# A change to a kernel

A Trainium2 kernel in Tile. Each change is traced through the code before it is run; then its result is given, and at the end why.

## The inputs

From the reference program:

~~~python
D_MODEL = 1024
BATCH = 1
SEQ = 1024
DEPTH = 2
HEAD_DIM = 64
N_GROUPS = 4
GROUP_WIDTH = D_MODEL // N_GROUPS
N_GROUP_HEADS = GROUP_WIDTH // HEAD_DIM
N_IN_SLICES = 13
D_IN = N_IN_SLICES * GROUP_WIDTH
D_FF = 4 * D_MODEL
CONV_WIDTH = 4
RG_LRU_C = 8.0
RET_CHUNK = 128
HGRN_CHUNK = 64
SB_BLOCK = 128
ROPE_BASE = 10000.0
LN_EPS = 1e-5
NORM_EPS = 1e-6
GATE_FLOOR = 1e-30
DEEPNORM_ALPHA = (2 * DEPTH) ** 0.25
DEEPNORM_BETA = (8 * DEPTH) ** -0.25
kernel_name = "hybrid_rglru_retention_stickbreak_hgrn2"
_drawn_inputs = setup_inputs
def setup_inputs(seed: int = 0) -> dict:
    key = jax.random.key(seed)
    ks = jax.random.split(key, 24)
    f32 = jnp.float32
    nrm = lambda k, shape, s: jax.random.normal(k, shape, f32) * s
    lam_u = jax.random.uniform(ks[10], (DEPTH, GROUP_WIDTH), f32, minval=0.9, maxval=0.999)
    lam_p = lam_u ** (1.0 / RG_LRU_C)
    return {
        "x": jax.random.normal(ks[0], (BATCH, SEQ, D_MODEL), f32),
        "ln_in_g": 1.0 + nrm(ks[1], (D_MODEL,), 0.02),
        "ln_in_b": nrm(ks[2], (D_MODEL,), 0.02),
        "w_in": nrm(ks[3], (DEPTH, D_MODEL, D_IN), D_MODEL ** -0.5),
        "conv_w": nrm(ks[4], (DEPTH, CONV_WIDTH, GROUP_WIDTH), CONV_WIDTH ** -0.5),
        "conv_b": nrm(ks[5], (DEPTH, GROUP_WIDTH), 0.02),
        "rg_wa": nrm(ks[6], (DEPTH, N_GROUP_HEADS, HEAD_DIM, HEAD_DIM), HEAD_DIM ** -0.5),
        "rg_ba": nrm(ks[7], (DEPTH, N_GROUP_HEADS, HEAD_DIM), 0.1),
        "rg_wx": nrm(ks[8], (DEPTH, N_GROUP_HEADS, HEAD_DIM, HEAD_DIM), HEAD_DIM ** -0.5),
        "rg_bx": nrm(ks[9], (DEPTH, N_GROUP_HEADS, HEAD_DIM), 0.1),
        "rg_lambda": jnp.log(lam_p) - jnp.log1p(-lam_p),
        "ret_norm_g": 1.0 + nrm(ks[11], (DEPTH, GROUP_WIDTH), 0.02),
        "hgrn_lb_logits": nrm(ks[12], (DEPTH, GROUP_WIDTH), 0.5),
        "hgrn_norm_g": 1.0 + nrm(ks[13], (DEPTH, GROUP_WIDTH), 0.02),
        "w_out": nrm(ks[14], (DEPTH, D_MODEL, D_MODEL), D_MODEL ** -0.5 * DEEPNORM_BETA),
        "ln1_g": 1.0 + nrm(ks[15], (DEPTH, D_MODEL), 0.02),
        "ln1_b": nrm(ks[16], (DEPTH, D_MODEL), 0.02),
        "w_up": nrm(ks[17], (DEPTH, D_MODEL, D_FF), D_MODEL ** -0.5),
        "w_down": nrm(ks[18], (DEPTH, D_FF, D_MODEL), D_FF ** -0.5 * DEEPNORM_BETA),
        "ln2_g": 1.0 + nrm(ks[19], (DEPTH, D_MODEL), 0.02),
        "ln2_b": nrm(ks[20], (DEPTH, D_MODEL), 0.02),
    }
def setup_inputs(seed=0):
    import zlib
    import numpy as np
    out = dict(_drawn_inputs(seed))
    spreads = {}
    factors = {'conv_b': 3.026, 'rg_ba': 8.0, 'rg_bx': 8.0, 'ret_norm_g': 8.0, 'hgrn_norm_g': 8.0}
    for name, (base, spread) in spreads.items():
        noise = np.random.default_rng([zlib.crc32(name.encode()), seed]).standard_normal(out[name].shape)
        drawn = base * np.exp(spread * noise) if base else spread * noise
        out[name] = __import__('jax').numpy.asarray(drawn.astype(out[name].dtype))
    for name, factor in factors.items():
        out[name] = (out[name] * factor).astype(out[name].dtype)
    return out
~~~

## The kernel

This version passes the check below.

~~~python
from contextlib import ExitStack, nullcontext
import numpy as np
import concourse.bass as bass
import concourse.tile as tile
from concourse import mybir
from concourse._compat import with_exitstack
F32 = mybir.dt.float32
F32R = mybir.dt.float32r
BF16 = mybir.dt.bfloat16
U8 = mybir.dt.uint8
I32 = mybir.dt.int32
AF = mybir.ActivationFunctionType
ALU = mybir.AluOpType
AX = mybir.AxisListType
P = 128
S = 1024
DM = 1024
DEPTH = 2
KT = DM // P
NT = S // P
GW = 256
NH = 4
DH = 64
DFF = 4096
LN_EPS = 1e-5
NORM_EPS = 1e-6
GATE_FLOOR = 1e-30
ALPHA = (2 * DEPTH) ** 0.25
LEVELS = (1, 2, 4, 8, 16, 32)
NRAW, NW, NM, NZ = 2, 5, 11, 12
NPG, NPS, NPT, NPO = 3, 2, 2, 1
(A_X, A_G, R_Q, R_K, R_V, R_G, S_Q, S_K, S_V, D_Q, D_F, D_V, D_G) = range(13)
R_CW, R_CB, R_BA, R_BX, R_LAM, R_RG, R_HG, R_LB, N_ROWS = 0, 16, 20, 24, 28, 32, 36, 40, 44
@with_exitstack
def trunk_kernel(ctx, tc, x, ln_in_g, ln_in_b, w_in, conv_w, conv_b, rg_wa, rg_ba, rg_wx, rg_bx, rg_lambda,
                 ret_norm_g, hgrn_lb_logits, hgrn_norm_g, w_out, ln1_g, ln1_b, w_up, w_down, ln2_g, ln2_b,
                 c_ident, c_neg16, c_lmask, c_diag, c_decay, c_rot, c_gam, out, dbg=None):
    nc = tc.nc
    V, A, T = nc.vector, nc.scalar, nc.tensor
    cpool = ctx.enter_context(tc.tile_pool(name="const", bufs=1))
    big = ctx.enter_context(tc.tile_pool(name="big", bufs=1))
    mid = ctx.enter_context(tc.tile_pool(name="mid", bufs=1))
    sm = ctx.enter_context(tc.tile_pool(name="small", bufs=8))
    pg = ctx.enter_context(tc.tile_pool(name="pg", bufs=NPG, space=bass.MemoryType.PSUM))
    pm = ctx.enter_context(tc.tile_pool(name="pm", bufs=1, space=bass.MemoryType.PSUM))
    dpool = ctx.enter_context(tc.tile_pool(name="spill", bufs=1, space=bass.MemoryType.DRAM))
    RES1, RES2 = nc.gpsimd, nc.gpsimd
    def t_act(dt, shape, nm):
        return big.tile(shape, dt, tag="act", name=nm, bufs=8)
    def t_raw(nm):
        return big.tile([P, 1024], F32, tag="wraw", name=nm, bufs=NRAW)
    def t_w(nm):
        return big.tile([P, 1024], F32R, tag="w", name=nm, bufs=2 * NW)
    def t_z(shape, nm, dt=F32):
        return big.tile(shape, dt, tag="z", name=nm, bufs=NZ)
    def t_u(dt, shape, nm):
        return big.tile(shape, dt, tag="u", name=nm, bufs=4)
    def t_m(shape, nm):
        return mid.tile(shape, F32, tag="m", name=nm, bufs=NM)
    def t_s(shape, nm):
        return sm.tile(shape, F32, tag="s", name=nm, bufs=10)
    def p_g():
        return pg.tile([P, 512], F32, tag="g", name="pg")
    def p_s():
        return pm.tile([P, 512], F32, tag="s", name="ps", bufs=NPS)
    def p_t():
        return pm.tile([P, 512], F32, tag="t", name="pt", bufs=NPT)
    def p_o():
        return pm.tile([P, 512], F32, tag="o", name="po", bufs=NPO)
    def weave(*gens):
        gens = list(gens)
        while gens:
            gens = [g for g in gens if next(g, g) is not g]
    def boost():
        return tc.high_priority()
    K = {}
    K["eps"] = cpool.tile([P, 1], F32, name="eps")
    V.memset(K["eps"], LN_EPS)
    A.activation(t_s([P, 1], "warm"), K["eps"], AF.Sqrt)
    def bcast_rows(vec):
        t = t_z([P, DM], "lnp")
        nc.sync.dma_start(out=t, in_=vec.rearrange("(o d) -> o d", o=1).to_broadcast([P, DM]))
        return t
    def rsqrt_small(var, scale, eps, n, nm):
        ve = t_s([P, n], nm + "ve")
        V.tensor_scalar(out=ve, in0=var, scalar1=scale, scalar2=eps, op0=ALU.mult, op1=ALU.add)
        r, t = t_s([P, n], nm + "r"), t_s([P, n], nm + "t")
        V.tensor_scalar(out=r.bitcast(I32), in0=ve.bitcast(I32), scalar1=1, scalar2=None, op0=ALU.logical_shift_right)
        V.tensor_scalar(out=r.bitcast(I32), in0=r.bitcast(I32), scalar1=-1.0, scalar2=float(0x5F3759DF),
                        op0=ALU.mult, op1=ALU.add)
        for _ in range(3):
            V.tensor_tensor(out=t, in0=r, in1=r, op=ALU.mult)
            V.scalar_tensor_tensor(out=t, in0=t, scalar=-0.5, in1=ve, op0=ALU.mult, op1=ALU.mult)
            V.scalar_tensor_tensor(out=r, in0=t, scalar=1.5, in1=r, op0=ALU.add, op1=ALU.mult)
        return r
    def ln_stats(zs):
        n = len(zs)
        st, mv = t_s([P, n, 2, 6], "lnst"), t_s([P, n, 2], "lnmv")
        for i, z in enumerate(zs):
            for j in range(2):
                V.bn_stats(out=st[:, i, j, :], in_=z[:, 512 * j:512 * j + 512])
            V.bn_aggr(out=mv[:, i, :], in_=st[:, i].rearrange("p a b -> p (a b)"))
        var = mv[:, :, 1]
        ve, r, t = t_s([P, n], "lnve"), t_s([P, n], "lnr"), t_s([P, n], "lnt")
        A.activation(r, var, AF.Sqrt, bias=K["eps"])
        V.tensor_scalar(out=ve, in0=var, scalar1=LN_EPS, scalar2=-0.5, op0=ALU.add, op1=ALU.mult)
        V.reciprocal(out=r, in_=r)
        V.tensor_tensor(out=t, in0=r, in1=r, op=ALU.mult)
        V.tensor_tensor(out=t, in0=t, in1=ve, op=ALU.mult)
        V.scalar_tensor_tensor(out=r, in0=t, scalar=1.5, in1=r, op0=ALU.add, op1=ALU.mult)
        return mv[:, :, 0], r
    def ln_unit(zs):
        mean, r = ln_stats(zs)
        for i, z in enumerate(zs):
            V.tensor_scalar(out=z, in0=z, scalar1=mean[:, i:i + 1], scalar2=r[:, i:i + 1], op0=ALU.subtract,
                            op1=ALU.mult)
    def ln_full(z, gb, bb, dst):
        mean, r = ln_stats([z])
        for i in range(2):
            c = slice(512 * i, 512 * i + 512)
            V.scalar_tensor_tensor(out=z[:, c], in0=z[:, c], scalar=mean, in1=gb[:, c], op0=ALU.subtract, op1=ALU.mult)
            V.scalar_tensor_tensor(out=z[:, c], in0=z[:, c], scalar=r, in1=bb[:, c], op0=ALU.mult, op1=ALU.add)
            nc.sync.dma_start(out=dst[:, c], in_=z[:, c])
    class Act:
        def __init__(self, nm):
            self.hi = [[None] * 2 for _ in range(2)]
            self.lo = [[None] * 2 for _ in range(2)]
            self.nm = nm
        def alloc(self, half, g):
            if self.hi[half][g] is None:
                self.hi[half][g] = t_act(F32R, [P, 4, 512], f"{self.nm}h{half}{g}")
                self.lo[half][g] = t_act(F32R, [P, 4, 512], f"{self.nm}l{half}{g}")
            return self.hi[half][g], self.lo[half][g]
        def get(self, which, kt, half):
            return (self.hi if which == 0 else self.lo)[half][kt // 4][:, kt % 4, :]
    def to_act(act, zs, pr, which, hi_on_act):
        half, o = pr // 2, (pr % 2) * 2 * P
        lc = K["lnc"]
        for g in range(4):
            pt = p_t().rearrange("p (k c) -> p k c", k=2)
            h32 = t_m([P, 2, 2 * P], "h32")
            for j in range(2):
                k = 2 * g + j
                for i in range(2):
                    T.transpose(pt[:, j, i * P:(i + 1) * P], zs[i][:, k * P:(k + 1) * P], ident)
                c = 16 * which + k
                A.activation(h32[:, j, :], pt[:, j, :], AF.Identity, scale=lc[:, c:c + 1], bias=lc[:, c + 8:c + 9])
            hi, lo = act.alloc(half, g // 2)
            ks = slice(2 * (g % 2), 2 * (g % 2) + 2)
            hs, ls = hi[:, ks, o:o + 2 * P], lo[:, ks, o:o + 2 * P]
            if hi_on_act:
                A.activation(hs, h32, AF.Copy)
            else:
                V.tensor_copy(hs, h32)
            V.tensor_tensor(out=ls, in0=h32, in1=hs.bitcast(F32), op=ALU.subtract)
    def split_w(raw, nm):
        hi, lo = t_w(nm + "h"), t_w(nm + "l")
        with boost():
            A.activation(hi, raw, AF.Copy)
            V.tensor_tensor(out=lo, in0=raw, in1=hi.bitcast(F32), op=ALU.subtract)
        return hi, lo
    def load_cols(w, cols, nm):
        parts = []
        for g in range(2):
            raw = t_raw(nm)
            rv = raw.rearrange("p (k c) -> p k c", k=4)
            o = 0
            for c0, n in cols:
                nc.sync.dma_start(out=rv[:, :, o:o + n],
                                  in_=w[512 * g:512 * g + 512, c0:c0 + n].rearrange("(k p) c -> p k c", p=P))
                o += n
            hi, lo = [t.rearrange("p (k c) -> p k c", k=4) for t in split_w(raw, nm)]
            parts += [(hi[:, k, :], lo[:, k, :]) for k in range(4)]
        return parts
    def load_rows(w, r0, nm):
        raw = t_raw(nm)
        nc.sync.dma_start(out=raw, in_=w[r0:r0 + P, :])
        return split_w(raw, nm)
    def mm3(ps, pairs):
        n = len(pairs)
        for i, ((ah, al), (bh, bl)) in enumerate(pairs):
            T.matmul(ps, ah, bh, start=(i == 0), stop=False)
            T.matmul(ps, ah, bl, start=False, stop=False)
            T.matmul(ps, al, bh, start=False, stop=(i == n - 1))
    def gemm_cm(w, mt, act, half):
        ps = p_g()
        c = slice(mt * P, mt * P + P)
        mm3(ps, [((w[k][0][:, c], w[k][1][:, c]), (act.get(0, k, half), act.get(1, k, half))) for k in range(KT)])
        return ps
    def gemm_tm(ps, w, act, nt):
        half, t = nt // 4, slice((nt % 4) * P, (nt % 4) * P + P)
        mm3(ps, [((act.get(0, k, half)[:, t], act.get(1, k, half)[:, t]), w[k])
                 for k in range(KT)])
    def gemm_tm_pair(w, act, pr):
        ps = p_g().rearrange("p (t c) -> p t c", t=2)
        for i in range(2):
            gemm_tm(ps[:, i, :], w, act, 2 * pr + i)
        return ps
    def rows_to_cols(col, rows):
        n = rows.shape[0]
        pt = p_t()
        T.transpose(pt[:, :n], rows, ident[:n, :n])
        V.tensor_copy(col, pt[:, :n])
    def load_ln_params():
        rows = t_m([16 * 4, P], "lnrow")
        for i, ap in enumerate((ln_in_g, ln_in_b, ln1_g[0], ln1_b[0], ln2_g[0], ln2_b[0], ln1_g[1], ln1_b[1])):
            nc.scalar.dma_start(out=rows[8 * i:8 * i + 8, :], in_=ap.rearrange("(k p) -> k p", p=P))
        K["lnc"] = cpool.tile([P, 64], F32, name="lnc")
        rows_to_cols(K["lnc"], rows)
    def load_params():
        rows = t_m([N_ROWS, P], "prow")
        for r0, ap in ((R_CW, conv_w.rearrange("l w (k p) -> (l w k) p", p=P)),
                       (R_CB, conv_b.rearrange("l (k p) -> (l k) p", p=P)),
                       (R_BA, rg_ba.rearrange("l (k h) j -> (l k) (h j)", h=2)),
                       (R_BX, rg_bx.rearrange("l (k h) j -> (l k) (h j)", h=2)),
                       (R_LAM, rg_lambda.rearrange("l (k p) -> (l k) p", p=P)),
                       (R_RG, ret_norm_g.rearrange("l (k p) -> (l k) p", p=P)),
                       (R_HG, hgrn_norm_g.rearrange("l (k p) -> (l k) p", p=P)),
                       (R_LB, hgrn_lb_logits.rearrange("l (k p) -> (l k) p", p=P))):
            nc.scalar.dma_start(out=rows[r0:r0 + ap.shape[0], :], in_=ap)
        col = cpool.tile([P, N_ROWS], F32, name="pcol")
        rows_to_cols(col, rows)
        lam = col[:, R_LAM:R_LAM + 4]
        cf = cpool.tile([P, 2, 4], F32, name="cf")
        e = t_s([P, 4], "e")
        A.activation(e, lam, AF.Abs)
        A.activation(e, e, AF.Exp, scale=-1.0)
        V.tensor_scalar(out=e, in0=e, scalar1=1.0, scalar2=None, op0=ALU.add)
        A.activation(e, e, AF.Ln)
        V.scalar_tensor_tensor(out=e, in0=lam, scalar=0.0, in1=e, op0=ALU.min, op1=ALU.subtract)
        V.tensor_scalar(out=cf[:, 0, :], in0=e, scalar1=8.0, scalar2=0.0, op0=ALU.mult, op1=ALU.min)
        V.tensor_scalar(out=cf[:, 1, :], in0=cf[:, 0, :], scalar1=-1.0, scalar2=None, op0=ALU.mult)
        lg = col[:, R_LB:R_LB + 4].rearrange("p (l k) -> p l k", l=2)
        mx = t_s([P, 2], "mx")
        V.tensor_tensor(out=mx, in0=lg[:, 0, :], in1=lg[:, 1, :], op=ALU.max)
        ex = t_s([P, 2, 2], "ex")
        for l in range(2):
            V.tensor_tensor(out=ex[:, l, :], in0=lg[:, l, :], in1=mx, op=ALU.subtract)
        A.activation(ex, ex, AF.Exp)
        sme = t_s([P, 2], "sme")
        V.tensor_tensor(out=sme, in0=ex[:, 0, :], in1=ex[:, 1, :], op=ALU.add)
        V.reciprocal(out=sme, in_=sme)
        for l in range(2):
            V.tensor_tensor(out=ex[:, l, :], in0=ex[:, l, :], in1=sme, op=ALU.mult)
        lb = cpool.tile([P, 2, 2, 2], F32, name="lb")
        V.tensor_tensor(out=lb[:, 0, 0, :], in0=ex[:, 0, :], in1=ex[:, 0, :], op=ALU.subtract)
        V.tensor_tensor(out=lb[:, 0, 1, :], in0=ex[:, 0, :], in1=ex[:, 1, :], op=ALU.add)
        V.tensor_tensor(out=lb[:, 0, 1, :], in0=lb[:, 0, 1, :], in1=ex[:, 0, :], op=ALU.subtract)
        V.tensor_scalar(out=lb[:, 1], in0=lb[:, 0], scalar1=-1.0, scalar2=1.0, op0=ALU.mult, op1=ALU.add)
        return col, cf, lb
    def seg(s, kt=None):
        return [(s * GW, GW)] if kt is None else [(s * GW + kt * P, P)]
    def mixer_d(l, act, wv):
        sg, lbc = K["col"], K["lb"]
        vt = [t_z([P, 8, 2, DH], f"dv{h}") for h in range(2)]
        gt = [t_z([P, 8, 2, DH], f"dg{h}") for h in range(2)]
        def proj_qf(hp):
            w = load_cols(w_in[l], seg(D_Q, hp) + seg(D_F, hp), "wd")
            q, k, f = [], [], []
            oml, lb_ = lbc[:, 1, l, hp:hp + 1], lbc[:, 0, l, hp:hp + 1]
            for half in range(2):
                pq = gemm_cm(w, 0, act, half)
                qt = t_m([P, 512], "dq")
                A.activation(qt, pq, AF.Copy)
                pf = gemm_cm(w, 1, act, half)
                kt_, ft = t_m([P, 512], "dk"), t_m([P, 512], "df")
                A.activation(kt_, pf, AF.Sigmoid, scale=-1.0)
                A.activation(ft, pf, AF.Sigmoid)
                V.tensor_scalar(out=kt_, in0=kt_, scalar1=oml, scalar2=None, op0=ALU.mult)
                V.tensor_scalar(out=ft, in0=ft, scalar1=oml, scalar2=lb_, op0=ALU.mult, op1=ALU.add)
                V.tensor_scalar(out=ft, in0=ft, scalar1=GATE_FLOOR, scalar2=1.0, op0=ALU.max, op1=ALU.min)
                q.append(qt), k.append(kt_), f.append(ft)
            return q, k, f
        def spread(dst, ps, pr, fn):
            pv = ps.rearrange("p t (hp h e) -> p t hp h e", hp=2, h=2)
            c0 = 4 * (pr % 2)
            dv = dst[pr // 2][:, c0:c0 + 4].rearrange("p (t par) hp e -> p t par hp e", par=2)
            for par in range(2):
                for h in range(2):
                    fn(dv[DH * h:DH * h + DH, :, par], pv[DH * par:DH * par + DH, :, :, h, :])
        def proj_v():
            w = wv or load_cols(w_in[l], seg(D_V), "wd")
            for pr in range(4):
                spread(vt, gemm_tm_pair(w, act, pr), pr, lambda d, s_: A.activation(d, s_, AF.Copy))
        def silu(d, s_):
            A.activation(d, s_, AF.Sigmoid)
            V.tensor_tensor(out=d, in0=s_, in1=d, op=ALU.mult)
        def proj_g():
            w = load_cols(w_in[l], seg(D_G), "wd")
            for pr in range(4):
                spread(gt, gemm_tm_pair(w, act, pr), pr, silu)
        def unit(hp, half, q, k, f, state):
            at = t_m([P, 8, DH], "dat")
            t64 = t_s([P, 8], "dt64")
            v = vt[half][:, :, hp, :]
            hr = [slice(0, DH), slice(DH, P)]
            def pairs():
                for c in range(8):
                    for h in range(2):
                        yield c, hr[h], slice(c * DH, (c + 1) * DH)
            def scores():
                ps = p_s().rearrange("p (c t) -> p c t", c=8)
                for c, r, cs in pairs():
                    T.matmul(ps[r, c, :], k[r, cs], q[r, cs], start=True, stop=True)
                return ps
            ps = scores()
            V.tensor_tensor(out=at, in0=ps, in1=K["diag"].unsqueeze(1).to_broadcast([P, 8, DH]), op=ALU.mult)
            V.tensor_tensor(out=q, in0=q, in1=f, op=ALU.mult)
            yield
            tot = f
            for i, m in enumerate(LEVELS):
                ps = scores()
                V.copy_predicated(at, K["lmask"][:, i, :].unsqueeze(1).to_broadcast([P, 8, DH]), ps)
                n = 512 // (2 * m)
                tv = tot.rearrange("p (n two) -> p n two", two=2)
                qv = q.rearrange("p (n two m) -> p n two m", two=2, m=m)
                kv = k.rearrange("p (n two m) -> p n two m", two=2, m=m)
                V.tensor_tensor(out=qv[:, :, 1, :], in0=qv[:, :, 1, :],
                                in1=tv[:, :, 0:1].to_broadcast([P, n, m]), op=ALU.mult)
                V.tensor_tensor(out=kv[:, :, 0, :], in0=kv[:, :, 0, :],
                                in1=tv[:, :, 1:2].to_broadcast([P, n, m]), op=ALU.mult)
                tot = f[:, :n] if n > 8 else t64
                V.tensor_tensor(out=tot, in0=tv[:, :, 0], in1=tv[:, :, 1], op=ALU.mult)
                yield
            pt = p_t().rearrange("p (c d) -> p c d", c=8)
            for c, r, cs in pairs():
                T.matmul(pt[r, c, :], k[r, cs], ident[r, r], start=True, stop=True)
            km = k.rearrange("p (c d) -> p c d", c=8)
            A.activation(km, pt, AF.Copy)
            yield
            pk = p_t().rearrange("p (c e) -> p c e", c=8)
            for c, r, cs in pairs():
                T.matmul(pk[r, c, :], km[r, c, :], v[r, c, :], start=True, stop=True)
            st = f.rearrange("p (c e) -> p c e", c=8)
            if half == 0:
                V.memset(st[:, 0, :], 0.0)
                s_out = sm.tile([P, DH], F32, tag="dso", name="dso", bufs=2)
                state.append(s_out)
            else:
                V.tensor_copy(st[:, 0, :], state[0])
                s_out = None
            for c in range(8):
                d = st[:, c + 1, :] if c < 7 else s_out
                if d is not None:
                    V.scalar_tensor_tensor(out=d, in0=st[:, c, :], scalar=tot[:, c:c + 1], in1=pk[:, c, :],
                                           op0=ALU.mult, op1=ALU.add)
            yield
            po = p_o().rearrange("p (c e) -> p c e", c=8)
            for c, r, cs in pairs():
                T.matmul(po[r, c, :], at[r, c, :], v[r, c, :], start=True, stop=False)
                T.matmul(po[r, c, :], q[r, cs], st[r, c, :], start=False, stop=True)
            yield
            ym = at
            A.activation(ym, po, AF.Square)
            ms = t_s([P, 8], "dms")
            V.tensor_reduce(out=ms, in_=ym, axis=AX.X, op=ALU.add)
            r = rsqrt_small(ms, 1.0 / DH, NORM_EPS, 8, "dn")
            V.tensor_tensor(out=ym, in0=po, in1=r.unsqueeze(2).to_broadcast([P, 8, DH]), op=ALU.mult)
            V.tensor_tensor(out=ym, in0=ym, in1=gt[half][:, :, hp, :], op=ALU.mult)
            yield
            pt = p_t()
            for c, r, cs in pairs():
                T.matmul(pt[r, cs], ym[r, c, :], ident[r, r], start=True, stop=True)
            A.activation(y[:, hp, half * 512:half * 512 + 512], pt, AF.Identity,
                         scale=sg[:, R_HG + 2 * l + hp:R_HG + 2 * l + hp + 1])
        y = t_u(F32, [P, 2, S], "yd")
        proj_v()
        proj_g()
        for hp in range(2):
            q, k, f = proj_qf(hp)
            with boost():
                state = []
                weave(*[unit(hp, h, q[h], k[h], f[h], state) for h in range(2)])
        return y
    def mixer_c(l, act):
        vt = t_u(F32, [P, 8, 256], "cv")
        def proj_v():
            w = load_cols(w_in[l], seg(S_V), "wc")
            for pr in range(4):
                A.activation(vt[:, 2 * pr:2 * pr + 2, :], gemm_tm_pair(w, act, pr), AF.Copy)
        def proj_qk(hp):
            w = load_cols(w_in[l], seg(S_Q, hp) + seg(S_K, hp), "wc")
            q, k = [[t_z([P, S], f"c{n}{h}", F32R) for h in range(2)] for n in "qk"]
            kl = t_z([P, S], "ckl", F32R)
            hr = [slice(0, DH), slice(DH, P)]
            for half in range(2):
                s = slice(half * 512, half * 512 + 512)
                ps = gemm_cm(w, 0, act, half)
                for h in range(2):
                    A.activation(q[h][hr[h], s], ps[hr[h], :], AF.Copy)
                    V.tensor_tensor(out=q[h][hr[1 - h], s], in0=ps[hr[h], :], in1=q[h][hr[h], s].bitcast(F32),
                                    op=ALU.subtract)
                ps = gemm_cm(w, 1, act, half)
                for h in range(2):
                    A.activation(k[h][hr[h], s], ps[hr[h], :], AF.Copy)
                    A.activation(k[h][hr[1 - h], s], ps[hr[h], :], AF.Copy)
                    V.tensor_tensor(out=kl[hr[h], s], in0=ps[hr[h], :], in1=k[h][hr[h], s].bitcast(F32),
                                    op=ALU.subtract)
            return q, k + [kl]
        def block(hp, nb, q, k, po):
            L = (nb + 1) * P
            segs = [(0, L)] if L <= 512 else [(512, L), (0, 512)]
            carry = [None, None]
            for (k0, k1) in segs:
                wd = k1 - k0
                n = wd // P
                diag = k1 == L
                wts = []
                for par in range(2):
                    hr = slice(DH * par, DH * par + DH)
                    pz = p_s()
                    qb = q[par][:, nb * P:(nb + 1) * P]
                    T.matmul(pz[:, :wd], qb, k[par][:, k0:k1], start=True, stop=False)
                    T.matmul(pz[:, :wd], qb[hr], k[2][hr, k0:k1], start=False, stop=not diag)
                    if diag:
                        T.matmul(pz[:, wd - P:wd], K["ident16"], K["neg16"], start=False, stop=True)
                    a, s = t_m([P, 512], "ca"), t_m([P, 512], "cs")
                    A.activation(a[:, :wd], pz[:, :wd], AF.Sigmoid, scale=-0.125)
                    A.activation(s[:, :wd], pz[:, :wd], AF.Sigmoid, scale=0.125)
                    V.tensor_tensor_scan(out=a[:, :wd][:, ::-1], data0=a[:, :wd][:, ::-1],
                                         data1=K["zero"].to_broadcast([P, wd]), initial=1.0 if diag else carry[par],
                                         op0=ALU.mult, op1=ALU.add)
                    V.tensor_tensor(out=s[:, :wd - 1], in0=s[:, :wd - 1], in1=a[:, 1:wd], op=ALU.mult)
                    if not diag:
                        V.tensor_tensor(out=s[:, wd - 1:wd], in0=s[:, wd - 1:wd], in1=carry[par], op=ALU.mult)
                    if k0 > 0:
                        cc = t_s([P, 1], "cc")
                        V.tensor_copy(cc, a[:, 0:1])
                        carry[par] = cc
                    pt = p_t()
                    for j in range(n):
                        T.transpose(pt[:, j * P:(j + 1) * P], s[:, j * P:(j + 1) * P], ident)
                    wt = a
                    A.activation(wt[:, :wd], pt[:, :wd], AF.Copy)
                    wts.append(wt)
                for j in range(n):
                    kb = k0 // P + j
                    for par in range(2):
                        e = (2 * hp + par) * DH
                        T.matmul(po[DH * par:DH * par + DH, (nb % 4) * P:(nb % 4 + 1) * P],
                                 vt[:, kb, e:e + DH], wts[par][:, j * P:(j + 1) * P],
                                 start=(diag and j == 0), stop=(k0 == 0 and j == n - 1))
        def pair(hp, q, k):
            for half in range(2):
                po = p_o()
                for nb in range(4 * half, 4 * half + 4):
                    block(hp, nb, q, k, po)
                A.activation(y[:, hp, half * 512:half * 512 + 512], po, AF.Copy)
        q0, k0 = proj_qk(0)
        proj_v()
        y = t_u(F32, [P, 2, S], "yc")
        with boost():
            pair(0, q0, k0)
        q1, k1 = proj_qk(1)
        with boost():
            pair(1, q1, k1)
        return y
    def proj_b(l, act, which, dst):
        for i, s in enumerate(which):
            w = load_cols(w_in[l], seg(s), "wb")
            for pr in range(4):
                ps = gemm_tm_pair(w, act, pr)
                d = dst[pr][:, i]
                if s == R_G:
                    A.activation(d, ps, AF.Sigmoid)
                    V.tensor_tensor(out=d, in0=ps, in1=d, op=ALU.mult)
                else:
                    A.activation(d, ps, AF.Copy)
    def rotary(qk):
        wk = t_u(F32, [P, 2, 2, 512], "rot")
        for pr in range(4):
            for which in range(2):
                ct = wk[:, which, 0].rearrange("p (y h d) -> p y h d", y=2, d=32)
                tb = wk[:, which, 1].rearrange("p (h two d) -> p h two d", two=2, d=32)
                nc.sync.dma_start(out=ct, in_=c_rot[pr, which])
                d = qk[pr][:, which].rearrange("p t (h two d) -> p (t h) two d", two=2, d=32)
                V.tensor_tensor(out=tb[:, :, 0, :], in0=d[:, :, 1, :], in1=ct[:, 1], op=ALU.mult)
                V.tensor_tensor(out=tb[:, :, 1, :], in0=d[:, :, 0, :], in1=ct[:, 1], op=ALU.mult)
                V.tensor_tensor(out=d, in0=d, in1=ct[:, 0].unsqueeze(2).to_broadcast([P, 8, 2, 32]), op=ALU.mult)
                V.tensor_tensor(out=d[:, :, 0, :], in0=d[:, :, 0, :], in1=tb[:, :, 0, :], op=ALU.subtract)
                V.tensor_tensor(out=d[:, :, 1, :], in0=d[:, :, 1, :], in1=tb[:, :, 1, :], op=ALU.add)
    def mixer_b(l, qk, vg, y):
        st = sm.tile([P, 2, P], F32, tag="bst", name="bst", bufs=1)
        V.memset(st, 0.0)
        for pr in range(4):
            po = p_o().rearrange("p (t c) -> p t c", t=2)
            for t in range(2):
                pt = p_t().rearrange("p (a c) -> p a c", a=4)
                for i in range(2):
                    for hp in range(2):
                        T.transpose(pt[:, 2 * i + hp, :], qk[pr][:, i, t, hp * P:(hp + 1) * P], ident)
                qT = t_m([P, 4, P], "bqT")
                A.activation(qT, pt, AF.Copy)
                sc = t_m([P, 4, P], "bsc")
                scv = sc.rearrange("p (hp h) i -> p hp h i", h=2)
                for h in range(2):
                    r = slice(DH * h, DH * h + DH)
                    psc = p_s()[:, :256].rearrange("p (hp i) -> p hp i", hp=2)
                    for hp in range(2):
                        T.matmul(psc[:, hp, :], qT[r, 2 + hp, :], qT[r, hp, :], start=True, stop=True)
                    V.tensor_tensor(out=scv[:, :, h, :], in0=psc, in1=K["decay"][:, h], op=ALU.mult)
                for hp in range(2):
                    T.matmul(po[:, t, P * hp:P * hp + P], qT[:, hp, :], st[:, hp, :], start=True, stop=False)
                    for h in range(2):
                        hc = slice(P * hp + DH * h, P * hp + DH * h + DH)
                        T.matmul(po[:, t, hc], sc[:, 2 * hp + h, :], vg[pr][:, 0, t, hc], start=False, stop=(h == 1))
                if pr == 3 and t == 1:
                    continue
                pk = p_t()
                for h in range(4):
                    hr = slice(DH * (h % 2), DH * (h % 2) + DH)
                    hc = slice(DH * h, DH * h + DH)
                    T.matmul(pk[hr, DH * (h // 2):DH * (h // 2) + DH], qk[pr][:, 1, t, hc],
                             vg[pr][:, 0, t, hc], start=True, stop=True)
                for h in range(2):
                    r = slice(DH * h, DH * h + DH)
                    for hp in range(2):
                        V.scalar_tensor_tensor(out=st[r, hp, r], in0=st[r, hp, r], scalar=K["gam"][r, hp:hp + 1],
                                               in1=pk[r, DH * hp:DH * hp + DH], op0=ALU.mult, op1=ALU.add)
            bs, mv = t_s([P, 8, 6], "bbs"), t_s([P, 8, 2], "bmv")
            pv = po.rearrange("p t (h e) -> p (t h) e", e=DH)
            for i in range(8):
                V.bn_stats(out=bs[:, i, :], in_=pv[:, i, :])
                V.bn_aggr(out=mv[:, i, :], in_=bs[:, i, :])
            r = rsqrt_small(mv[:, :, 1], 1.0, NORM_EPS, 8, "bn")
            ym = t_m([P, 2, 256], "bym")
            yv = ym.rearrange("p t (h e) -> p (t h) e", e=DH)
            V.tensor_tensor(out=yv, in0=pv, in1=mv[:, :, 0:1].to_broadcast([P, 8, DH]), op=ALU.subtract)
            V.tensor_tensor(out=yv, in0=yv, in1=r.unsqueeze(2).to_broadcast([P, 8, DH]), op=ALU.mult)
            V.tensor_tensor(out=ym, in0=ym, in1=vg[pr][:, 1], op=ALU.mult)
            pt = p_t().rearrange("p (hp t c) -> p hp t c", hp=2, t=2)
            for hp in range(2):
                for t in range(2):
                    T.transpose(pt[:, hp, t, :], ym[:, t, hp * P:(hp + 1) * P], ident)
                A.activation(y[:, hp, pr * 256:pr * 256 + 256].rearrange("p (t c) -> p t c", t=2), pt[:, hp],
                             AF.Identity, scale=K["col"][:, R_RG + 2 * l + hp:R_RG + 2 * l + hp + 1])
            yield
    def proj_a(l, act):
        xs, gs = [], []
        for kt in range(2):
            w = load_cols(w_in[l], seg(A_X, kt) + seg(A_G, kt), "wa")
            xa, g = t_z([P, S], "axa"), t_z([P, S], "ag")
            for half in range(2):
                hs = slice(512 * half, 512 * half + 512)
                A.activation(xa[:, hs], gemm_cm(w, 0, act, half), AF.Copy)
                A.activation(g[:, hs], gemm_cm(w, 1, act, half), AF.Gelu_apprx_tanh)
            xs.append(xa), gs.append(g)
        return xs, gs
    def mixer_a(l, xs, gs, y):
        col, cf = K["col"], K["cf"]
        bd = t_m([P, 2, 2, P], "bd")
        V.memset(bd, 0.0)
        for g, wg in ((0, rg_wa), (1, rg_wx)):
            for par in range(2):
                r = slice(DH * par, DH * par + DH)
                nc.sync.dma_start(out=bd[r, g, :, r], in_=wg[l].rearrange("(k two) i j -> two i k j", two=2)[par])
        hs = [None, None]
        def pc(row, kt):
            return col[:, row + 2 * l + kt:row + 2 * l + kt + 1]
        def unit(kt, half):
            t0 = 512 * half
            xa = xs[kt]
            xc = t_m([P, 512], "axc")
            def cw(w):
                return col[:, R_CW + 8 * l + 2 * w + kt:R_CW + 8 * l + 2 * w + kt + 1]
            V.tensor_scalar(out=xc, in0=xa[:, t0:t0 + 512], scalar1=cw(3), scalar2=pc(R_CB, kt),
                            op0=ALU.mult, op1=ALU.add)
            for w in (2, 1, 0):
                d = 3 - w
                o = max(0, d - t0)
                V.scalar_tensor_tensor(out=xc[:, o:], in0=xa[:, t0 + o - d:t0 + 512 - d], scalar=cw(w), in1=xc[:, o:],
                                       op0=ALU.mult, op1=ALU.add)
            pr_, pi = p_s(), p_s()
            T.matmul(pr_, bd[:, 0, kt, :], xc, start=True, stop=True)
            T.matmul(pi, bd[:, 1, kt, :], xc, start=True, stop=True)
            r, ig = t_m([P, 512], "ar"), t_m([P, 512], "ai")
            A.activation(r, pr_, AF.Sigmoid, bias=pc(R_BA, kt))
            A.activation(ig, pi, AF.Sigmoid, bias=pc(R_BX, kt))
            V.tensor_tensor(out=xc, in0=xc, in1=ig, op=ALU.mult)
            th = ig
            A.activation(th, r, AF.Tanh, scale=cf[:, 1, 2 * l + kt:2 * l + kt + 1])
            A.activation(r, r, AF.Exp, scale=cf[:, 0, 2 * l + kt:2 * l + kt + 1])
            a2 = t_m([P, 512], "aa")
            A.activation(a2, r, AF.Square)
            V.scalar_tensor_tensor(out=a2, in0=a2, scalar=1.0, in1=th, op0=ALU.add, op1=ALU.mult)
            A.activation(a2, a2, AF.Sqrt)
            V.tensor_tensor(out=xc, in0=xc, in1=a2, op=ALU.mult)
            h = a2
            V.tensor_tensor_scan(out=h, data0=r, data1=xc, initial=0.0 if half == 0 else hs[kt],
                                 op0=ALU.mult, op1=ALU.add)
            if half == 0:
                hs[kt] = sm.tile([P, 1], F32, tag="ahs", name="ahs", bufs=2)
                V.tensor_copy(hs[kt], h[:, 511:512])
            V.tensor_tensor(out=y[:, kt, t0:t0 + 512], in0=h, in1=gs[kt][:, t0:t0 + 512], op=ALU.mult)
        for kt in range(2):
            for half in range(2):
                unit(kt, half)
    def cload(nm, ap, dt=F32):
        K[nm] = cpool.tile(list(ap.shape), dt, name=nm)
        if dt == F32:
            nc.scalar.dma_start(out=K[nm], in_=ap)
        else:
            t = t_m(list(ap.shape), "c32")
            nc.scalar.dma_start(out=t, in_=ap)
            V.tensor_copy(K[nm], t)
    spill = dpool.tile([NT, P, DM], F32, name="spill")
    def residual_rows(g, b):
        r = bcast_rows(g), bcast_rows(b)
        for t in r:
            V.tensor_scalar(out=t, in0=t, scalar1=ALPHA, scalar2=None, op0=ALU.mult)
        return r
    def residual(z, gb, bb, eng):
        eng.tensor_tensor(out=z, in0=z, in1=gb, op=ALU.mult)
        eng.tensor_tensor(out=z, in0=z, in1=bb, op=ALU.add)
    act = Act("x0")
    zs = [t_z([P, DM], "z") for _ in range(NT)]
    def load_x(nt):
        nc.sync.dma_start(out=zs[nt], in_=x[0, nt * P:(nt + 1) * P, :])
    for nt in range(2):
        load_x(nt)
    ident = cpool.tile([P, P], F32, name="ident")
    nc.sync.dma_start(out=ident, in_=c_ident)
    load_ln_params()
    first_w = load_cols(w_in[0], [(D_V * GW, GW)], "wd")
    for nt in range(2, NT):
        load_x(nt)
    for pr in range(NT // 2):
        zp = zs[2 * pr:2 * pr + 2]
        ln_unit(zp)
        to_act(act, zp, pr, 0, True)
        for i in range(2):
            nc.sync.dma_start(out=spill[2 * pr + i], in_=zp[i])
    res_g, res_b = ln_in_g, ln_in_b
    K["col"], K["cf"], K["lb"] = load_params()
    cload("diag", c_diag)
    cload("lmask", c_lmask, U8)
    cload("ident16", c_ident, BF16)
    cload("neg16", c_neg16, BF16)
    cload("decay", c_decay)
    cload("gam", c_gam)
    K["zero"] = cpool.tile([P, 1], F32, name="zero")
    V.memset(K["zero"], 0.0)
    for l in range(DEPTH):
        ys = [None] * 4
        ys[3] = mixer_d(l, act, first_w if l == 0 else None)
        ys[2] = mixer_c(l, act)
        qk = [t_z([P, 2, 2, 256], f"bqk{i}") for i in range(4)]
        proj_b(l, act, (R_Q, R_K), qk)
        rotary(qk)
        xs, gs = proj_a(l, act)
        ys[0] = t_u(F32, [P, 2, S], "ya")
        with boost():
            mixer_a(l, xs, gs, ys[0])
        vg = [t_z([P, 2, 2, 256], f"bvg{i}") for i in range(4)]
        proj_b(l, act, (R_V, R_G), vg)
        ya = Act("y")
        def split_y(g, t0, n):
            half, o = t0 // 512, t0 % 512
            hi, lo = ya.alloc(half, g // 2)
            ks = slice(2 * (g % 2), 2 * (g % 2) + 2)
            src = ys[g][:, :, t0:t0 + n]
            A.activation(hi[:, ks, o:o + n], src, AF.Copy)
            V.tensor_tensor(out=lo[:, ks, o:o + n], in0=src, in1=hi[:, ks, o:o + n].bitcast(F32), op=ALU.subtract)
        for half in range(2):
            for g in (3, 2, 0):
                split_y(g, 512 * half, 512)
        ys[1] = t_u(F32, [P, 2, S], "yb")
        with boost():
            for pr, _ in enumerate(mixer_b(l, qk, vg, ys[1])):
                split_y(1, 256 * pr, 256)
        if dbg is not None and l == dbg[0]:
            for g in range(4):
                nc.sync.dma_start(out=dbg[1][g], in_=ys[g])
        gb, bb = residual_rows(res_g, res_b)
        zs = []
        for nt in range(NT):
            z = t_z([P, DM], "z")
            nc.sync.dma_start(out=z, in_=spill[nt])
            residual(z, gb, bb, RES1)
            zs.append(z)
        act = Act("m")
        for cq in (0, 2):
            ws = [load_cols(w_out[l], [((cq + i) * 256, 256)], "wo") for i in range(2)]
            for nt in range(NT):
                for i in range(2):
                    ps = p_g()[:, :256]
                    gemm_tm(ps, ws[i], ya, nt)
                    zc = zs[nt][:, (cq + i) * 256:(cq + i) * 256 + 256]
                    V.tensor_tensor(out=zc, in0=zc, in1=ps, op=ALU.add)
                if cq == 2 and nt % 2:
                    ln_unit(zs[nt - 1:nt + 1])
                    to_act(act, zs[nt - 1:nt + 1], nt // 2, 2 * l + 1, True)
        nxt = Act("x") if l + 1 < DEPTH else None
        NCH = DFF // 512
        for c in range(NCH):
            us, wu = [None, None], [None, None]
            for i, half in ((0, 0), (1, 0), (0, 1), (1, 1)) if c == 0 else ((0, 0), (0, 1), (1, 0), (1, 1)):
                if wu[i] is None:
                    wu[i] = load_cols(w_up[l], [(c * 512 + i * 256, 256)], "wu")
                    us[i] = t_u(F32R, [P, 2, S], "uh"), t_u(F32R, [P, 2, S], "ul")
                uh, ul = us[i]
                for f in range(2):
                    ps = gemm_cm(wu[i], f, act, half)
                    r, u = t_m([P, 512], "mr"), t_m([P, 512], "mu")
                    A.activation(r, ps, AF.Relu)
                    V.tensor_tensor(out=u, in0=ps, in1=r, op=ALU.mult)
                    s = slice(half * 512, half * 512 + 512)
                    A.activation(uh[:, f, s], u, AF.Copy)
                    V.tensor_tensor(out=ul[:, f, s], in0=u, in1=uh[:, f, s].bitcast(F32), op=ALU.subtract)
            if c == 0:
                gb, bb = residual_rows(ln1_g[l], ln1_b[l])
                for nt in range(NT):
                    residual(zs[nt], gb, bb, RES2)
            if c == NCH - 1 and nxt is None:
                gb, bb = bcast_rows(ln2_g[l]), bcast_rows(ln2_b[l])
            ws = [load_rows(w_down[l], c * 512 + i * P, "wd") for i in range(4)]
            for nt in range(NT):
                t = slice(nt * P, nt * P + P)
                for n in range(2):
                    ps = p_g()
                    o = slice(n * 512, n * 512 + 512)
                    mm3(ps, [((us[i][0][:, f, t], us[i][1][:, f, t]), (ws[2 * i + f][0][:, o], ws[2 * i + f][1][:, o]))
                             for i in range(2) for f in range(2)])
                    zc = zs[nt][:, o]
                    V.tensor_tensor(out=zc, in0=zc, in1=ps, op=ALU.add)
                if c == NCH - 1:
                    if nxt is None:
                        ln_full(zs[nt], gb, bb, out[0, nt * P:(nt + 1) * P, :])
                    elif nt % 2:
                        zp = zs[nt - 1:nt + 1]
                        ln_unit(zp)
                        to_act(nxt, zp, nt // 2, 2 * l + 2, True)
                        for i in range(2):
                            nc.sync.dma_start(out=spill[nt - 1 + i], in_=zp[i])
        act = nxt
        res_g, res_b = ln2_g[l], ln2_b[l]
def constants():
    f32 = np.float32
    ident = np.eye(P, dtype=f32)
    neg = np.where(np.arange(P)[None, :] < np.arange(P)[:, None], 0.0, -1e30).astype(f32)
    i = np.arange(DH)
    lm = np.zeros((P, len(LEVELS), DH), f32)
    for n, m in enumerate(LEVELS):
        kb, qb = i[:, None] // m, i[None, :] // m
        lm[:, n, :] = np.tile((qb % 2 == 1) & (kb == qb - 1), (2, 1))
    diag = np.tile(np.eye(DH, dtype=f32), (2, 1))
    lg = np.log1p(-np.exp2(-5.0 - np.arange(NH))).astype(f32).astype(np.float64)
    pos = np.arange(P, dtype=np.float64)
    dec = np.where(pos[:, None, None] <= pos[None, None, :], np.exp(-P * lg)[None, :, None], 0.0).astype(f32)
    dec = np.ascontiguousarray(dec.reshape(P, 2, 2, P).transpose(0, 2, 1, 3))
    gam = np.exp(P * lg).astype(f32)
    gcol = np.zeros((P, 2), f32)
    for h in range(NH):
        gcol[DH * (h % 2):DH * (h % 2) + DH, h // 2] = gam[h]
    inv = np.power(10000.0, -np.arange(0, DH, 2) / DH).astype(f32)
    ang = (np.arange(S, dtype=f32)[:, None] * inv[None, :]).astype(f32).astype(np.float64)
    cs = np.stack([np.cos(ang), np.sin(ang)])
    qd, kd = np.exp(lg[None, :] * (pos[:, None] + 1)), np.exp(lg[None, :] * (P - 1 - pos[:, None])) / 8.0
    rot = np.zeros((4, 2, P, 2, 2, NH, 32), f32)
    for pr in range(4):
        for t in range(2):
            c = cs[:, (2 * pr + t) * P:(2 * pr + t + 1) * P, :]
            for w, d in enumerate((qd, kd)):
                rot[pr, w, :, :, t] = np.einsum("ypd,ph->pyhd", c, d)
    rot = rot.reshape(4, 2, P, 2, 8, 32)
    return dict(c_ident=ident, c_neg16=neg, c_lmask=lm, c_diag=diag,
                c_decay=dec, c_rot=rot, c_gam=gcol)
_INS = ['x', 'ln_in_g', 'ln_in_b', 'w_in', 'conv_w', 'conv_b', 'rg_wa', 'rg_ba', 'rg_wx', 'rg_bx', 'rg_lambda',
        'ret_norm_g', 'hgrn_lb_logits', 'hgrn_norm_g', 'w_out', 'ln1_g', 'ln1_b', 'w_up', 'w_down', 'ln2_g', 'ln2_b']
_OUTS = [((1, S, DM), 'float32')]
def kernel(**inputs):
    import concourse.bacc as _bacc
    from concourse.bass_utils import run_bass_kernel_spmd as _run
    nc = _bacc.Bacc("TRN2", target_bir_lowering=False, num_devices=1, dynamic_dma_scratch_size=1024)
    arrays, args = {}, []
    given = {name: np.ascontiguousarray(inputs[name]) for name in _INS}
    given.update(constants())
    for name, a in given.items():
        arrays[f"in_{name}_dram"] = a
        args.append(nc.dram_tensor(f"in_{name}_dram", a.shape, mybir.dt.from_np(a.dtype), kind="ExternalInput").ap())
    for i, (shape, dtype) in enumerate(_OUTS):
        dt = mybir.dt.from_np(np.dtype(dtype))
        args.append(nc.dram_tensor(f"out_{i}_dram", shape, dt, kind="ExternalOutput").ap())
    with tile.TileContext(nc) as tc:
        trunk_kernel(tc, *args)
    r = _run(nc, [arrays], core_ids=[0])
    return r.results[0]["out_0_dram"]
~~~

## The check

Each version is built for the chip and then run in the instruction-level simulator with its race detector on. The run must end, and the outputs must be finite and agree with the reference within bounds. A version can fail by a data race, a semaphore race, a deadlock, NaN or inf, wrong values, a read of memory that it has not written, or a refusal by the build. The simulator fills memory that was never written with NaN and refuses most reads of bytes that still belong to an earlier tile. Tile gives a tile its slot at its first write; tiles of one tag take their slots in the order in which the code first writes them, while other ready work may be reordered; a deadlock over slots is found when the kernel is built.

## Change 1, to the kernel above

~~~diff
--- before.py
+++ after.py
@@ -44,6 +44,7 @@
     pg = ctx.enter_context(tc.tile_pool(name="pg", bufs=NPG, space=bass.MemoryType.PSUM))
     pm = ctx.enter_context(tc.tile_pool(name="pm", bufs=1, space=bass.MemoryType.PSUM))
     dpool = ctx.enter_context(tc.tile_pool(name="spill", bufs=1, space=bass.MemoryType.DRAM))
+    FIRST = ((0, 1), (1, 2), (2, 4), (4, 6), (6, 8))
     RES1, RES2 = nc.gpsimd, nc.gpsimd
     def t_act(dt, shape, nm):
         return big.tile(shape, dt, tag="act", name=nm, bufs=8)
@@ -133,25 +134,21 @@
             return self.hi[half][g], self.lo[half][g]
         def get(self, which, kt, half):
             return (self.hi if which == 0 else self.lo)[half][kt // 4][:, kt % 4, :]
-    def to_act(act, zs, pr, which, hi_on_act):
-        half, o = pr // 2, (pr % 2) * 2 * P
-        lc = K["lnc"]
-        for g in range(4):
-            pt = p_t().rearrange("p (k c) -> p k c", k=2)
-            h32 = t_m([P, 2, 2 * P], "h32")
-            for j in range(2):
-                k = 2 * g + j
-                for i in range(2):
+    def to_act(act, zs, nt, gcol, bcol):
+        half, o, n = nt // 4, (nt % 4) * P, len(zs)
+        kn = 4 // n
+        for g in range(KT // kn):
+            pt = p_t().rearrange("p (k c) -> p k c", k=kn)
+            h32 = t_m([P, kn, n * P], "h32")
+            for j in range(kn):
+                k = kn * g + j
+                for i in range(n):
                     T.transpose(pt[:, j, i * P:(i + 1) * P], zs[i][:, k * P:(k + 1) * P], ident)
-                c = 16 * which + k
-                A.activation(h32[:, j, :], pt[:, j, :], AF.Identity, scale=lc[:, c:c + 1], bias=lc[:, c + 8:c + 9])
-            hi, lo = act.alloc(half, g // 2)
-            ks = slice(2 * (g % 2), 2 * (g % 2) + 2)
-            hs, ls = hi[:, ks, o:o + 2 * P], lo[:, ks, o:o + 2 * P]
-            if hi_on_act:
-                A.activation(hs, h32, AF.Copy)
-            else:
-                V.tensor_copy(hs, h32)
+                A.activation(h32[:, j, :], pt[:, j, :], AF.Identity, scale=gcol[:, k:k + 1], bias=bcol[:, k:k + 1])
+            k0 = kn * g
+            hi, lo = act.alloc(half, k0 // 4)
+            hs, ls = [t[:, k0 % 4:k0 % 4 + kn, o:o + n * P] for t in (hi, lo)]
+            A.activation(hs, h32, AF.Copy)
             V.tensor_tensor(out=ls, in0=h32, in1=hs.bitcast(F32), op=ALU.subtract)
     def split_w(raw, nm):
         hi, lo = t_w(nm + "h"), t_w(nm + "l")
@@ -201,12 +198,16 @@
         pt = p_t()
         T.transpose(pt[:, :n], rows, ident[:n, :n])
         V.tensor_copy(col, pt[:, :n])
-    def load_ln_params():
-        rows = t_m([16 * 4, P], "lnrow")
-        for i, ap in enumerate((ln_in_g, ln_in_b, ln1_g[0], ln1_b[0], ln2_g[0], ln2_b[0], ln1_g[1], ln1_b[1])):
-            nc.scalar.dma_start(out=rows[8 * i:8 * i + 8, :], in_=ap.rearrange("(k p) -> k p", p=P))
-        K["lnc"] = cpool.tile([P, 64], F32, name="lnc")
-        rows_to_cols(K["lnc"], rows)
+    def load_ln_params(g, b, eng):
+        g, b = [ap.rearrange("(r p) -> r p", p=P) if len(ap.shape) == 1 else ap.rearrange("l (k p) -> (l k) p", p=P)
+                for ap in (g, b)]
+        n = g.shape[0]
+        rows = t_m([2 * n, P], "lnrow")
+        for i, ap in enumerate((g, b)):
+            eng.dma_start(out=rows[n * i:n * i + n, :], in_=ap)
+        col = cpool.tile([P, 2 * n], F32, name="lnc")
+        rows_to_cols(col, rows)
+        return col[:, :n], col[:, n:]
     def load_params():
         rows = t_m([N_ROWS, P], "prow")
         for r0, ap in ((R_CW, conv_w.rearrange("l w (k p) -> (l w k) p", p=P)),
@@ -616,20 +617,22 @@
     zs = [t_z([P, DM], "z") for _ in range(NT)]
     def load_x(nt):
         nc.sync.dma_start(out=zs[nt], in_=x[0, nt * P:(nt + 1) * P, :])
-    for nt in range(2):
-        load_x(nt)
     ident = cpool.tile([P, P], F32, name="ident")
-    nc.sync.dma_start(out=ident, in_=c_ident)
-    load_ln_params()
+    nc.scalar.dma_start(out=ident, in_=c_ident)
+    load_x(0)
+    ln_in = load_ln_params(ln_in_g, ln_in_b, nc.scalar)
+    load_x(1)
     first_w = load_cols(w_in[0], [(D_V * GW, GW)], "wd")
     for nt in range(2, NT):
         load_x(nt)
-    for pr in range(NT // 2):
-        zp = zs[2 * pr:2 * pr + 2]
+    for n0, n1 in FIRST:
+        zp = zs[n0:n1]
         ln_unit(zp)
-        to_act(act, zp, pr, 0, True)
-        for i in range(2):
-            nc.sync.dma_start(out=spill[2 * pr + i], in_=zp[i])
+        to_act(act, zp, n0, *ln_in)
+        for i in range(n0, n1):
+            nc.sync.dma_start(out=spill[i], in_=zs[i])
+    ln1 = load_ln_params(ln1_g, ln1_b, nc.gpsimd)
+    ln2 = load_ln_params(ln2_g, ln2_b, nc.gpsimd)
     res_g, res_b = ln_in_g, ln_in_b
     K["col"], K["cf"], K["lb"] = load_params()
     cload("diag", c_diag)
@@ -689,7 +692,7 @@
                     V.tensor_tensor(out=zc, in0=zc, in1=ps, op=ALU.add)
                 if cq == 2 and nt % 2:
                     ln_unit(zs[nt - 1:nt + 1])
-                    to_act(act, zs[nt - 1:nt + 1], nt // 2, 2 * l + 1, True)
+                    to_act(act, zs[nt - 1:nt + 1], nt - 1, *[c[:, 8 * l:8 * l + 8] for c in ln1])
         nxt = Act("x") if l + 1 < DEPTH else None
         NCH = DFF // 512
         for c in range(NCH):
@@ -729,7 +732,7 @@
                     elif nt % 2:
                         zp = zs[nt - 1:nt + 1]
                         ln_unit(zp)
-                        to_act(nxt, zp, nt // 2, 2 * l + 2, True)
+                        to_act(nxt, zp, nt - 1, *[c[:, 8 * l:8 * l + 8] for c in ln2])
                         for i in range(2):
                             nc.sync.dma_start(out=spill[nt - 1 + i], in_=zp[i])
         act = nxt
~~~

### Trace

1. Hunks in order.
 - `FIRST` is added: unit groups (0,1), (1,2), (2,4), (4,6), (6,8).
 - `to_act` takes a row tile index, `gcol` and `bcol`. It touches PSUM tag "t", mid tag "m" and the act tiles.
 - `load_ln_params(g, b, eng)` makes a "lnrow" tile (tag "m") and `col = cpool.tile([P, 2 * n], F32, name="lnc")`, and returns two column views.
 - Start-up: `ident` moves to the scalar queue, `load_x(0)` and `load_x(1)` surround the first `load_ln_params`, and the loop runs over `FIRST`. `ln1` and `ln2` are loaded after it from gpsimd.
 - Two later call sites pass `nt - 1` and 8-column slices of `ln1` and `ln2`.

2. `to_act` with n = 1, nt = 0. `half, o, n = 0, 0, 1`, `kn = 4`, and g runs over 0 and 1. `pt` is viewed as [128, 4, 128], which is 512 fp32 and one bank. For g = 0, k = 0..3, and each transpose writes `pt[:, j, 0:128]`. `h32` is [128, 4, 128], 2 KiB, the same bytes as the earlier [128, 2, 256]. `k0` is 0 then 4, so `alloc(0, 0)` and `alloc(0, 1)`, with `hs = t[:, 0:4, 0:128]`. Shapes of `hs` and `h32` agree.

3. nt = 1: o = 128, the columns beside the first. n = 2, nt = 2: `kn = 2`, o = 256, g = 0..3, `k0` = 0, 2, 4, 6, so `k0 % 4` is 0, 2, 0, 2 and the columns are 256:512. nt = 4: half = 1, o = 0. nt = 6: half = 1, o = 256. All eight row tiles and all eight k are covered once. The later calls use nt - 1 = 0, 2, 4, 6 with n = 2, which gives the old layout. Indexing in the act tiles is right.

4. Does `ln_unit` accept one tile? `zs[0:1]` gives n = 1, `st` is [P, 1, 2, 6], `mv[:, :, 1]` is [P, 1], and `mean[:, 0:1]` is in range. `ln_full` already calls `ln_stats([z])` in this way. The spill loop stores `zs[i]` to `spill[i]` for i = 0..7, each once, so the reloads read written DRAM.

5. Shapes in `load_ln_params`. `ln_in_g` has shape (1024,), which gives [8, 128]; rows is [16, 128], and `col` is [128, 16] with gains in 0:8 and biases in 8:16. `ln1_g` has shape (2, 1024), which gives [16, 128]; rows is [32, 128], and the transpose uses `ident[:32, :32]`. `col` is [128, 32]: gains for layer l are at 8l:8l+8 of the first half and biases at the same place of the second. `*[c[:, 8 * l:8 * l + 8] for c in ln1]` picks both. The values would be correct if the columns survive.

6. Operands: `ident` comes by DMA on the scalar queue before its first transpose, and Tile tracks that dependency. The gpsimd queue issues plain fp32 copies from DRAM to SBUF; these are not transposes, so the Trainium skill's limit of DMA transpose to the hardware queues does not apply. Nothing is refused here.

7. Question: how many slots does "lnc" have? `cpool` is `tc.tile_pool(name="const", bufs=1)`, and the new call passes `name="lnc"` with no `tag` and no `bufs`. Without a tag, tiles share by name. The passing `cload` fits this: one line `K[nm] = cpool.tile(list(ap.shape), dt, name=nm)` makes "diag", "lmask", "decay" and others that must all live through both layers, and there the name differs at each call. The other pool tiles, "eps", "pcol", "cf", "lb", "ident" and "zero", also have one name each. In the passing kernel "lnc" was made once. Now three tiles are called "lnc", all assigned to the variable `col`, so keying by variable name would join them as well (with "pcol" added). Either reading leaves one slot for three tiles.

8. First handover, `ln_in` to `ln1`. The readers of `ln_in` are the `A.activation(..., scale=gcol[:, k:k + 1], bias=bcol[:, k:k + 1])` lines in the five `FIRST` trips, all written before the `ln1` load. `res_g, res_b = ln_in_g, ln_in_b` are the DRAM vectors and do not hold the tile. Those activations need x, `ident` and act tiles: four hi and lo pairs, 8 slots, all free. So the slot is released, and `V.tensor_copy(col, pt[:, :n])` for `ln1` can write it.

9. Second handover, `ln1` to `ln2`. The `ln2` tile is first written by its own `V.tensor_copy` at start-up, and needs the slot of `ln1`. The release of `ln1` depends on all of its accessors, and the last of these are the `to_act` activations with `c[:, 8 * l:8 * l + 8] for c in ln1` at l = 1.

10. Could the scheduler simply delay the `ln2` copy until `ln1` is finished? Other ready work may move ahead, so this has to be followed. The l = 1 reads of `ln1` transpose `zs` produced in layer 1, from `ya`, from the mixers on `act`, which is `nxt` of layer 0. `nxt` is filled by `to_act(nxt, zp, nt - 1, *[... for c in ln2])` at l = 0, c = 7. Those activations read the `ln2` columns, which exist only after the waiting copy.

11. The cycle is: the `ln2` copy waits for release of `ln1`; the release waits for the layer 1 reads; these wait for layer 1's input; that waits for the layer 0 reads of `ln2`; and those wait for the `ln2` copy. These are true data dependencies, so no reordering opens the cycle.

12. A nearer stop is possible as well. The transpose for `ln2` takes one of the two "t" PSUM slots and its "lnrow" tile one of the eleven "m" slots, and both stay held while the copy waits. The `pt` of `load_params` can take the other "t" slot, but later "t" tiles are first written in code order and come round to the held one. That too ends in waiting on the same slot, well before layer 1.

13. Remaining places. The slot would be sized to 32 fp32 columns, 128 bytes, less than the old 256, so there is no space question. `first_w` and the `zs` order are unchanged apart from queue order. The removed `hi_on_act` branch was always taken as True, so no wait goes with it.

14. Weighing: indices, shapes and operands in steps 2 to 6 hold. The fault is the reuse of the name "lnc" in a pool of one buffer while `ln1` and `ln2` must live together. Stale reads are not the first symptom, because the allocator makes the later tile wait for the earlier one's release. The forecast is that slot allocation finds a cycle at build time and reports a deadlock. The only doubt is the default tag rule, which the distinct names in `cload` support.

Verdict before the run: it deadlocks (chance of passing: 4 in 100).

### Result

The version deadlocked.

~~~text
DeadlockException: Deadlock detected!
Tile lnc_398 (needed by I-401, InstTensorCopy from kernel.py::200) is waiting for a slot of tag 'lnc' (without tag= or offset=, a tile's tag is its name) of pool 'const' (bufs=1); all of that tag's slots are held by lnc_391.
Tile pt_10566 (needed by I-10568, InstMatmult from kernel.py::146) is waiting for a slot of tag 't' of pool 'pm' (bufs=2); all of that tag's slots are held by pt_10554, pt_399.
Tile wd_12087 (needed by I-12088, InstDMACopy from kernel.py::166) is waiting for a slot of tag 'wraw' of pool 'big' (bufs=2); all of that tag's slots are held by wd_11431, wd_12080.
Tile wdh_11434 (needed by I-11436, InstActivation from kernel.py::156) is waiting for a slot of tag 'w' of pool 'big' (bufs=10); all of that tag's slots are held by wdh_10962, wdh_10968, wdh_11186, wdh_11192, wdh_11427, wdl_10963, wdl_10969, wdl_11187, wdl_11193, wdl_11428.
If the tiles on a line above must be live at the same time, raise bufs= for their tag or give some of them another tag.
  line 787, in kernel: with tile.TileContext(nc) as tc:
~~~

## Trying a fix

Steps 7 to 12 found this fault. `lnc_398` belongs to `ln1` or `ln2` and `lnc_391` to an earlier load; by steps 8 to 11 the pair is likely `ln2` waiting for `ln1`. The held `pt_399` is step 12's transpose tile. Tag 'lnc' needs room for columns that live together, so the line that makes them gets `bufs=3`.

~~~diff
--- before.py
+++ after.py
@@ -206,5 +206,5 @@
         for i, ap in enumerate((g, b)):
             eng.dma_start(out=rows[n * i:n * i + n, :], in_=ap)
-        col = cpool.tile([P, 2 * n], F32, name="lnc")
+        col = cpool.tile([P, 2 * n], F32, name="lnc", bufs=3)
         rows_to_cols(col, rows)
         return col[:, :n], col[:, n:]
~~~

Three calls make three "lnc" tiles, so with three slots no copy waits, the "t" slot of its transpose is released, and the later waits for "wraw" and "w" go with it. Three slots of 128 bytes take 384 bytes per partition against 256 in the passing kernel; the listed tiles appear to leave over 1 KiB. The remaining risk is the four small gpsimd loads, new to a queue with a small DMA scratch. Passing is expected. Chance of passing: 93 in 100.

The patched version passed the check.

The run confirms that three slots remove the deadlock and that the four gpsimd loads pass the check; the patched version was not run on a chip. The patch cures the fault: `ln_in`, `ln1` and `ln2` can be live together, and no order is added. It gives up no part of the change, only 128 bytes per partition more than the passing kernel's "lnc". The space left over was estimated, not measured.

## Why change 1 failed

The message gives the rule: "without tag= or offset=, a tile's tag is its name". Tiles of one tag share that tag's slots, and a pool with `bufs=1` gives each tag one slot unless the tile call sets its own count. The passing kernel was protected because it made "lnc" once, 64 columns for all eight vectors, so nothing competed for the slot.

On a chip. The build stops while the instructions are being ordered, so no program exists and nothing reaches a chip.

The trace in hindsight. The forecast of a deadlock was right. Steps 7, 9, 10 and 11 decided it and hold.

Step 12 is false twice. The "lnrow" tile does not stay held, against "both stay held while the copy waits": its last reader is the transpose, which can run, and only the "t" tile is named as held. Nor do later "t" tiles stop "well before layer 1" by coming "round to the held one": the free slot kept serving, likely up to the end of layer 0, where an activation needs `ln2`. That is the same fault, and the patched version does not have it.

The message settles step 7's open doubt: the tag is the name.

To carry over. When a helper that makes a persistent tile in a `bufs=1` pool is called more than once, check that each call gives a distinct name or tag, or that the tag has a slot for every tile live at once, and follow the last reader of each earlier tile against the first write of the next.
